# A change to a kernel

A Trainium2 kernel in raw Bass. Each change is traced through the code before it is run; then its result is given, and at the end why.

## The inputs

From the reference program:

~~~python
D_MODEL = 1024
BATCH = 1
SEQ = 2048
DEPTH = 1
DEC_BATCH = 8
DEC_SEQ = 4
PAST_LEN = 2048
PAGE_SIZE = 128
CHUNK = 128
A_GROUPS = 4
A_WIDTH = D_MODEL // 2
A_GROUP_DIM = A_WIDTH // A_GROUPS
HEAD_DIM = 64
B_HEADS = (D_MODEL // 2) // HEAD_DIM
B_KV_HEADS = 2
B_GROUP = B_HEADS // B_KV_HEADS
WINDOW = 128
ROPE_THETA = 10000.0
N_BRANCH = 2
N_GROUPS = 4
EXPERTS_PER_GROUP = 8
N_EXPERTS = N_GROUPS * EXPERTS_PER_GROUP
TOP_K = 2
EXPERT_HIDDEN = D_MODEL // 4
MOE_BLOCK = 128
EPS = 1e-6
Q_WIDTH = B_HEADS * HEAD_DIM
KV_WIDTH = B_KV_HEADS * HEAD_DIM
PROJ_SPLITS = [A_WIDTH, 2 * A_WIDTH, 2 * A_WIDTH + Q_WIDTH, 2 * A_WIDTH + Q_WIDTH + KV_WIDTH, 2 * A_WIDTH + Q_WIDTH + 2 * KV_WIDTH]
PROJ_COLS = 2 * A_WIDTH + Q_WIDTH + 2 * KV_WIDTH + N_BRANCH * D_MODEL
kernel_name = "gated_parallel_chunkmlp_swa_hmoe_step"
_drawn_inputs = setup_inputs
def setup_inputs(seed: int = 0) -> dict:
    key = jax.random.key(seed)
    ks = jax.random.split(key, 32)
    f32 = jnp.float32
    def nrm(k, shape, scale=1.0):
        return jax.random.normal(k, shape, f32) * scale
    L = DEPTH
    D = D_MODEL
    cw = min(WINDOW, PAST_LEN)
    return {
        'x_prompt': nrm(ks[0], (BATCH, SEQ, D)),
        'x_sample': nrm(ks[1], (DEC_BATCH, DEC_SEQ, D)),
        'cache_k': nrm(ks[2], (L, DEC_BATCH, cw, B_KV_HEADS, HEAD_DIM)),
        'cache_v': nrm(ks[3], (L, DEC_BATCH, cw, B_KV_HEADS, HEAD_DIM)),
        'c_prompt': nrm(ks[4], (BATCH, D)),
        'c_sample': nrm(ks[5], (DEC_BATCH, D)),
        'w_ada': nrm(ks[6], (L, D, 6 * D), 0.5 * D ** -0.5),
        'b_ada': nrm(ks[7], (L, 6 * D), 0.02),
        'norm1_g': 1.0 + nrm(ks[8], (L, D), 0.02),
        'w_in': nrm(ks[9], (L, D, PROJ_COLS), D ** -0.5),
        'ln_v_g': 1.0 + nrm(ks[10], (L, A_WIDTH), 0.02),
        'ln_v_b': nrm(ks[11], (L, A_WIDTH), 0.02),
        'w_s': nrm(ks[12], (L, A_GROUPS, CHUNK, CHUNK), CHUNK ** -0.5),
        'b_s': 1.0 + nrm(ks[13], (L, A_GROUPS, CHUNK), 0.02),
        'attn_sinks': nrm(ks[14], (L, B_HEADS), 0.5),
        'w_pa': nrm(ks[15], (L, A_WIDTH, D), A_WIDTH ** -0.5),
        'w_pb': nrm(ks[16], (L, Q_WIDTH, D), Q_WIDTH ** -0.5),
        'w_o': nrm(ks[17], (L, D, D), D ** -0.5),
        'norm2_g': 1.0 + nrm(ks[18], (L, D), 0.02),
        'w_rg': nrm(ks[19], (L, D, N_GROUPS), D ** -0.5),
        'b_rg': nrm(ks[20], (L, N_GROUPS), 0.01),
        'w_re': nrm(ks[21], (L, D, N_EXPERTS), D ** -0.5),
        'b_re': nrm(ks[22], (L, N_EXPERTS), 0.01),
        'w_gate': nrm(ks[23], (L, N_EXPERTS, D, EXPERT_HIDDEN), D ** -0.5),
        'w_up': nrm(ks[24], (L, N_EXPERTS, D, EXPERT_HIDDEN), D ** -0.5),
        'w_down': nrm(ks[25], (L, N_EXPERTS, EXPERT_HIDDEN, D), EXPERT_HIDDEN ** -0.5),
        'normf_g': 1.0 + nrm(ks[26], (D,), 0.02),
    }
def setup_inputs(seed=0):
    import zlib
    import numpy as np
    out = dict(_drawn_inputs(seed))
    spreads = {}
    factors = {'cache_k': 2.884,
     'norm1_g': 2.69,
     'ln_v_g': 2.686,
     'ln_v_b': 2.755,
     'b_s': 8.0,
     'attn_sinks': 63.882,
     'norm2_g': 5.338,
     'b_rg': 8.0,
     'b_re': 8.0,
     'normf_g': 7.669}
    for name, (base, spread) in spreads.items():
        noise = np.random.default_rng([zlib.crc32(name.encode()), seed]).standard_normal(out[name].shape)
        drawn = base * np.exp(spread * noise) if base else spread * noise
        out[name] = __import__('jax').numpy.asarray(drawn.astype(out[name].dtype))
    for name, factor in factors.items():
        out[name] = (out[name] * factor).astype(out[name].dtype)
    return out
~~~

## The kernel

This version passes the check below. Parts that the changes do not touch are left out, as marked.

~~~python
from contextlib import ExitStack
import numpy as np
import concourse.bass as bass
from concourse import mybir
F32 = mybir.dt.float32
F32R = mybir.dt.float32r
I32 = mybir.dt.int32
U32 = mybir.dt.uint32
ALU = mybir.AluOpType
ACT = mybir.ActivationFunctionType
AX_X = mybir.AxisListType.X
P = 128
D = 1024
KD = D // P
SEQ = 2048
PAST = 2048
DEC_B, DEC_T = 8, 4
# ... lines 18 to 20 left out
AW = 512
GROUPS_A = 4
HD = 64
NH = 8
NKV = 2
NC = NH // NKV
WIN = 128
N_GROUPS, PER_GROUP = 4, 8
NE = N_GROUPS * PER_GROUP
# ... lines 30 to 32 left out
MIX_COLS = 2 * AW + NH * HD + 2 * NKV * HD
# ... lines 34 to 40 left out
SHIFT1, SCALE1, GATE1, SHIFT2, SCALE2, GATE2 = range(6)
# ... lines 42 to 75 left out
def program(nc, a, outs):
    stack = ExitStack()
    with stack:
        def dram(name, shape, dt=F32):
            return nc.dram_tensor(name, shape, dt).ap()
# ... lines 81 to 91 left out
        kept = {
            "counts": stack.enter_context(nc.sbuf_tensor("expert_counts", [P, NE], F32)),
# ... lines 94 to 103 stand in the diff
        return ctx.enter_context(nc.sbuf_tensor(name, shape, dt))
    used = []
    def clear():
        nc.clear_and_free_semaphores(used)
        nc.all_engine_barrier()
    ctx.callback(clear)
    def sem(name):
        used.append(nc.alloc_semaphore(name))
        return used[-1]
    return sb, sem
def wait_apart(eng, sem, value, passed):
    eng.wait_ge(sem, value)
# ... lines 116 to 219 stand in the diff
        mod_s = sb("mod_sample", [MS, 2, D])
        u = sb("u_rows", [P, AW])
        v = sb("v_rows", [P, AW])
        ln = sb("ln_rows", [P, 2, AW])
        t1 = sb("rope_cos_part", [P, AW])
        t2 = sb("rope_sin_part", [P, AW])
        qr = sb("q_rotated", [P, NC, NKV, HD])
# ... lines 227 to 230 left out
        sc = sb("scores", [P, NH, 2 * P])
        pT = sb("probs_T", [P, 2 * NH, P])
        obT_f = sb("out_b_T_sample", [P, 4, MS])[:, :, :]
        oa = sb("out_a_rows", [P, AW])
# ... lines 235 to 246 left out
        sink_s = sb("sink_sample", [P, NKV])
        tiny = sb("tiny", [P, 64])
# ... lines 249 to 255 stand in the diff
        k_moved, v_moved = sem("k_moved"), sem("v_moved")
        sumsq, rrms, h_ready = sem("sumsq"), sem("rrms"), sem("h_ready")
        h_turned, hi_ready, lo_ready = sem("h_turned"), sem("h_hi_ready"), sem("h_lo_ready")
        q_done, kv_done, v_done, u_done = sem("q_proj"), sem("kv_proj"), sem("v_proj"), sem("u_proj")
        q_parts, k_parts, qk_rot = sem("q_parts"), sem("k_parts"), sem("qk_rotated")
        vb_ready, v_gelu, u_gelu = sem("vb_ready"), sem("v_gelu"), sem("u_gelu")
# ... lines 262 to 267 left out
        stored_h, stored_oa, stored_ob, stored_kv = sem("stored_h"), sem("stored_oa"), sem("stored_ob"), sem("stored_kv")
        ws_zeroed, ws_ready, ws_turned, wsT_ready = sem("w_s_zeroed"), sem("w_s_ready"), sem("w_s_turned"), sem("w_s_T_ready")
# ... lines 270 to 277 stand in the diff
        cv = mod[:, 1, :].rearrange("p (b d) -> p b d", b=DEC_B)
        ckT = x[:, :].rearrange("p (b r) -> p b r", b=DEC_B)
        HQ = NKV * NC * DEC_T
        q_apart = t1[:, 0:DEC_B * HQ].rearrange("p (b r) -> p b r", b=DEC_B)
        assert 4 * HQ == P and DEC_B == 8
        s_rows = sc[:, 0:2, 0:P + DEC_T]
        pT_s = pT[:, 0:2, :].rearrange("p a b -> p (a b)")
        pT2_s = pT[0:DEC_T, 2:4, :].rearrange("p a b -> p (a b)")
# ... lines 286 to 294 stand in the diff
            sp.dma_start(ln[:, 1, :], a["ln_v_b"][0:1, :].to_broadcast([P, AW])).then_inc(const_in, 16)
            sp.dma_start(mask[:, :, :], a["mask"].rearrange("p (n k) -> p n k", n=2)).then_inc(const_in, 16)
# ... lines 297 to 307 stand in the diff
                sp.dma_start(mask_s[:, :], a["mask_s"]).then_inc(sample_in, 16)
                with nc.allow_non_contiguous_dma(reason="a few small transposed vectors, once"):
                    for g in range(GROUPS_A):
                        sp.dma_start(bs_s[:, g:g + 1], a["b_s"][0, g:g + 1, 0:DEC_T].unsqueeze(2)
                                     .to_broadcast([DEC_B, DEC_T, 1])).then_inc(sample_in, 16)
                    by_head = a["attn_sinks"].rearrange("o (h x) -> (o h) x", x=1)
                    for b in range(4):
                        for g in range(NKV):
                            at = b * HQ + g * NC * DEC_T
                            for j in range(2):
                                sp.dma_start(sink_s[at:at + NC * DEC_T, j:j + 1],
                                             by_head[g * NC:(g + 1) * NC, :].unsqueeze(1).to_broadcast([NC, DEC_T, 1])).then_inc(sample_in, 16)
            def stores(i, m):
                sp.wait_ge(lo_ready, i + 1)
                sp.wait_ge(hi_ready, i + 1)
                for n in range(2):
                    dst = s["hT"][bass.ds(i, 1), :, n * D:(n + 1) * D] if not isinstance(i, int) else s["hT"][i:i + 1, :, n * D:(n + 1) * D]
                    sp.dma_start(dst.rearrange("o p (k m) -> p (o k) m", m=P)[:, :, 0:m], hT[n][:, :, 0:m].bitcast(F32)).then_inc(stored_h, 16)
# ... lines 326 to 387 left out
            sp.wait_ge(stored_h, 32 * (NT + 1))
            sp.wait_ge(stored_oa, 16 * (NT + 1))
# ... lines 390 to 396 stand in the diff
            pool.wait_ge(half_ready, 1)
            def rms_root(i, m):
                wait_apart(pool, sumsq, i + 1, passed)
                pool.tensor_scalar(tiny[0:m, 1:2], tiny[0:m, 0:1], 1.0 / D, EPS, ALU.mult, ALU.add).then_inc(mean_sq, 1)
                pool.wait_ge(mean_sq, i + 1)
                pool.tensor_tensor(tiny[0:m, 2:3], tiny[0:m, 1:2], half[0:m, :], ALU.pow).then_inc(rrms, 1)
            def ln_root(i, m):
                wait_apart(pool, lnr_in, i + 1, passed)
                pool.tensor_scalar(tiny[0:m, 3:4], stats[0:m, 7:8], EPS, None, ALU.add).then_inc(var_eps, 1)
                pool.wait_ge(var_eps, i + 1)
                pool.tensor_tensor(tiny[0:m, 4:5], tiny[0:m, 3:4], half[0:m, :], ALU.pow).then_inc(lnr, 1)
            rms_root(0, P)
            rms_root(1, P)
            pool.wait_ge(ws_zeroed, 3)
            pool.wait_ge(const_in, 16 * 6)
            pool.affine_select(out=ws[:, :, :], in_=ws[:, :, :], compare_op=ALU.is_ge, fill=0.0, base=0,
                               pattern=[[0, GROUPS_A], [-1, P]], channel_multiplier=1).then_inc(ws_ready, 1)
            pool.wait_ge(cache_in, 16 * DEC_B)
            pool.affine_select(out=ws_s[:, :, :], in_=ws_s[:, :, :], compare_op=ALU.is_ge, fill=0.0, base=0,
                               pattern=[[0, GROUPS_A], [-1, MS]], channel_multiplier=1).then_inc(ws_ready, 1)
            with pool.Fori(0, NT - 2) as i:
                ln_root(i, P)
                rms_root(i + 2, P)
            ln_root(NT - 2, P)
            rms_root(S, MS)
            ln_root(NT - 1, P)
            ln_root(S, MS)
        @block.scalar
        def _(act):
# ... lines 426 to 440 left out
            def keep_v(i, first):
                if not first:
                    act.wait_ge(pv_done, i)
                nc.scalar.copy(vv[:, 0, :], vv[:, 1, :]).then_inc(v_moved, 1)
                act.wait_ge(v_moved, i * 2 + 1)
                nc.scalar.copy(vv[:, 1, :], vv[:, 2, :]).then_inc(v_moved, 1)
            def back_probs(i):
                act.wait_ge(p_turned, i + 1)
                for n in (6, 7):
                    last = nc.scalar.copy(pT[:, 4 * n - 16:4 * n - 12, :], ps[n][:, :].rearrange("p (k m) -> p k m", m=P))
                last.then_inc(pT_a, 1)
            def back_out(i):
                act.wait_ge(pv_done, i + 1)
                if not isinstance(i, int) or i > 0:
                    act.wait_ge(stored_ob, i * 16)
                nc.scalar.copy(obT[:, 0, :], ps[4][:, :]).then_inc(obT_hi, 1)
            def values(i, m, first):
                act.wait_ge(kv_done, i + 1)
# ... lines 459 to 467 stand in the diff
                if not first:
                    act.wait_ge(k_moved, i)
                nc.scalar.copy(kT[:, 1, 0:m], ps[1][:, 0:m]).then_inc(kT_ready, 1)
            def gelu_u(i, m, first):
# ... lines 472 to 478 stand in the diff
                    act.wait_ge(stored_oa, i * 16)
                view = lambda t: t.rearrange("p (k m) -> p k m", m=P)[:, :, 0:m]
                nc.scalar.copy(view(oaT[:, 0, :]), view(ps[2][:, :])).then_inc(oaT_hi, 1)
            def softmax(i):
                for h in range(NH):
                    act.wait_ge(maxed, i * 2 + 1 + h // 4)
                    last = nc.scalar.activation(sc[:, h, :], sc[:, h, :], ACT.Exp, scale=HD ** -0.5,
                                                bias=tiny[:, 16 + h:17 + h], accum_out=tiny[:, 32 + h:33 + h])
# ... lines 487 to 493 stand in the diff
                if first:
                    act.wait_ge(ws_turned, 1)
                    nc.scalar.copy(wsT[:, :, :], ps[6][:, :].rearrange("p (g i) -> p g i", i=P)).then_inc(wsT_ready, 1)
                    nc.scalar.copy(wsT_s[:, :, :], ps[7][0:MS, 0:4 * MS].rearrange("p (g i) -> p g i", i=MS)).then_inc(wsT_ready, 1)
# ... lines 498 to 500 left out
                gelu_u(i, P, first)
                high(i + 1, m_next)
# ... lines 503 to 510 stand in the diff
            with act.Fori(1, NT - 2) as i:
# ... lines 512 to 533 left out
        def _(dve):
            def norm(i, m, g):
                dve.wait_ge(rrms, i + 1)
                nc.vector.scalar_tensor_tensor(out=x[0:m, :], in0=x[0:m, :], scalar=tiny[0:m, 2:3], in1=g[0:m, 0, :],
                                               op0=ALU.mult, op1=ALU.mult).then_inc(d_norm, 1)
                dve.wait_ge(d_norm, i + 1)
                nc.vector.tensor_tensor(x[0:m, :], x[0:m, :], g[0:m, 1, :], ALU.add).then_inc(h_ready, 1)
# ... lines 541 to 566 left out
            def keys(i, m, c):
# ... lines 568 to 570 left out
                nc.vector.tensor_tensor(kr[0:m, :], t1[0:m, 0:128], t2[0:m, 0:128], ALU.add).then_inc(qk_rot, 1)
            def norm_v(i, m, c, between=None):
                dve.wait_ge(v_gelu, i + 1)
# ... lines 574 to 578 left out
                nc.vector.tensor_scalar(v[0:m, :], v[0:m, :], stats[0:m, 6:7], tiny[0:m, 4:5], ALU.subtract, ALU.mult).then_inc(d_front, 1)
# ... lines 580 to 583 left out
                dve.wait_ge(d_front, c.next())
# ... lines 585 to 590 stand in the diff
                    at = slice(g * P, (g + 1) * P)
                    last = nc.vector.scalar_tensor_tensor(out=oa[0:m, at], in0=ps[3][0:m, at], scalar=b[0:m, g:g + 1],
                                                          in1=u[0:m, at], op0=ALU.add, op1=ALU.mult)
                last.then_inc(oa_ready, 1)
            def low_a(i, m):
                dve.wait_ge(oaT_hi, i + 1)
                view = lambda t: t.rearrange("p (k m) -> p k m", m=P)[:, :, 0:m]
                nc.vector.tensor_tensor(view(oaT[:, 1, :]), view(ps[2][:, :]), view(oaT[:, 0, :]).bitcast(F32),
                                        ALU.subtract).then_inc(oaT_lo, 1)
# ... lines 600 to 635 left out
            def low_b(i):
                dve.wait_ge(obT_hi, i + 1)
                nc.vector.tensor_tensor(obT[:, 1, :], ps[4][:, :], obT[:, 0, :].bitcast(F32), ALU.subtract).then_inc(obT_lo, 1)
            def tile(i, mask_i, first=False, m_next=P, g_next=mod):
# ... lines 640 to 644 left out
                norm(i + 1, m_next, g_next)
# ... lines 646 to 648 left out
                low(i + 1, m_next)
# ... lines 650 to 658 stand in the diff
                tile(i, mask[:, 1, :])
# ... lines 660 to 671 left out
            for g in range(NKV):
                half = slice(g * HD, (g + 1) * HD)
                own = q_apart[half, :, g * NC * DEC_T:(g + 1) * NC * DEC_T].rearrange("p b (c t) -> p c b t", c=NC)
                nc.vector.tensor_copy(own, qT[half, :, 0:MS].rearrange("p c (b t) -> p c b t", b=DEC_B)).then_inc(smp_dve, 1)
# ... lines 676 to 708 left out
            nc.vector.tensor_tensor(view(obT[:, 1, :]), obT_f, view(obT[:, 0, :]).bitcast(F32), ALU.subtract).then_inc(obT_lo, 1)
        @block.tensor
        def _(pe):
            ident = kept["ident"]
            def turn(out, src, m=P):
                return nc.tensor.transpose(out, src, ident[0:m, 0:m])
            def turn_h(i, m, first=False):
                pe.wait_ge(h_ready, i + 1)
# ... lines 717 to 719 left out
                for k in range(KD):
                    last = turn(ps[k // 4][:, (k % 4) * P:(k % 4) * P + m], x[0:m, k * P:(k + 1) * P], m)
                last.then_inc(h_turned, 1)
            def project(bank, at, n, m, ks=range(KD)):
                for k in ks:
# ... lines 725 to 742 stand in the diff
                            t = 2 * h + j
                            last = turn(ps[4 + t // 4][:, (t % 4) * P:(t % 4 + 1) * P], sc[:, h, j * P:(j + 1) * P])
                    last.then_inc(p_turned, 1)
                pe.wait_ge(qk_rot, i + 1)
                for c in range(NC):
                    turn(ps[0][:, c * P:c * P + m], qr[0:m, c, :, :].rearrange("p g d -> p (g d)"), m)
                turn(ps[1][:, 0:m], kr[0:m, :], m).then_inc(qk_turned, 1)
                if first:
                    pe.wait_ge(ws_ready, 2)
                    for g in range(GROUPS_A):
                        turn(ps[6][:, g * P:(g + 1) * P], ws[:, g, :])
                    for g in range(GROUPS_A):
                        last = turn(ps[7][0:MS, g * MS:(g + 1) * MS], ws_s[:, g, :], MS)
# ... lines 756 to 763 stand in the diff
                    for j in range(2):
                        for g in range(NKV):
                            heads = pT[:, 2 * NC * g:2 * NC * (g + 1), :].rearrange("p (h j) q -> p h j q", j=2)[:, :, j, :]
# ... lines 767 to 773 stand in the diff
                if first:
# ... lines 775 to 779 left out
            def turn_cache():
                pe.wait_ge(cache_in, 16 * (DEC_B + 2))
                for n in range(2):
                    for b in range(4):
                        last = turn(ps[6 + n][:, b * P:(b + 1) * P], ck[:, 4 * n + b, :])
                    last.then_inc(smp_turned, 1)
# ... lines 786 to 792 stand in the diff
                    last = nc.tensor.matmul(ps[4 + h // 2][:, (h % 2) * 2 * P:(h % 2 + 1) * 2 * P],
# ... lines 794 to 796 left out
            def turn_a(i, m):
                pe.wait_ge(oa_ready, i + 1)
# ... lines 799 to 804 stand in the diff
            scores(0, True)
# ... lines 806 to 820 left out
            for b in range(DEC_B):
                rows = slice(b % 4 * HQ, (b % 4 + 1) * HQ)
                nc.tensor.matmul(ps[4 + b // 4][rows, 0:P], q_apart[:, b, :], ckT[:, b, :], start=True, stop=True,
                                 tile_position=(0, b % 4 * HQ))
# ... lines 825 to 841 left out
def gate_a(nc, a, s, kept, sem, ps, weights, shared):
    with ExitStack() as ctx:
        sb = lambda name, shape, dt=F32: ctx.enter_context(nc.sbuf_tensor(name, shape, dt))
        w, raw, raw_in, raw_hi, raw_lo = weights
# ... lines 846 to 849 left out
        R = 1 + DEC_B
        PARTS = (GATE1, SHIFT2, SCALE2, GATE2)
# ... lines 852 to 860 left out
        tanhed, ma_ready, pb_ready = sem("ga_tanh"), sem("ga_ma"), sem("ga_pb_rows")
        stored_ma, stored_pb = (sem("ga_st_ma0"), sem("ga_st_ma1")), (sem("ga_st_pb0"), sem("ga_st_pb1"))
        wc_in, c_ready, ada_done = (sem("ga_wc_in0"), sem("ga_wc_in1")), sem("ga_c_now"), sem("ga_ada")
        bias_in, ada_rows, ada_scaled, ada_stored = sem("ga_bias_in"), sem("ga_ada_rows"), sem("ga_ada_scaled"), sem("ga_ada_stored")
        passed = sem("ga_waits_passed")
        shared.update(gated=gated, pa_done=pa_done, pb_done=pb_done, tanhed=tanhed, ma_ready=ma_ready, pb_ready=pb_ready,
                      stored_ma=stored_ma, stored_pb=stored_pb, ada_rows=ada_rows, ada_stored=ada_stored)
        def slices():
# ... lines 869 to 958 left out
        def on_vector(dve):
# ... lines 960 to 962 left out
            def condition(i, k, half, before):
                if before is not None:
                    wait_apart(dve, ada_done, before, passed)
                nc.vector.tensor_copy(c_now[half][:, :], kept["c_t"][:, bass.ds(k, 1), :].rearrange("p o r -> p (o r)")).then_inc(c_ready, 1)
# ... lines 967 to 985 left out
            for half in range(2):
                dve.wait_ge(ada_done, NT - 1 + half)
                at = slice(half * 512, (half + 1) * 512)
                for j in range(4):
                    rows = slice(32 * j, 32 * j + R)
                    nc.vector.tensor_tensor(sums[rows, at], ps[6 + half][rows, :], sums[rows, at], ALU.add).then_inc(ada_rows, 1)
            dve.wait_ge(ada_rows, 8)
            rows = slice(32 * PARTS.index(SCALE2), 32 * PARTS.index(SCALE2) + R)
# ... lines 994 to 996 left out
        def on_tensor(pe):
# ... lines 998 to 1021 left out
            def condition(i, half, landed, first=False, last=False):
                pe.wait_ge(wc_in[half], landed)
                pe.wait_ge(c_ready, i + 1)
                for j in range(4):
                    done = nc.tensor.matmul(ps[6 + half][32 * j:32 * j + R, :], c_now[half][:, :], wc[half][:, j, :],
                                            start=first, stop=last, tile_position=(0, 32 * j))
                done.then_inc(ada_done, 1)
# ... lines 1029 to 1041 left out
def gate_b(nc, a, s, kept, sem, ps, weights, shared, small, ready, early):
    with ExitStack() as ctx:
        sb = lambda name, shape, dt=F32: ctx.enter_context(nc.sbuf_tensor(name, shape, dt))
        KW = 2 * KD
        w, raw, raw_in, raw_hi, raw_lo = weights
# ... lines 1047 to 1050 left out
        mT = [sb(f"merged_T_{n}", [P, D], F32R) for n in ("hi", "lo")]
# ... lines 1052 to 1060 left out
        before = sb("before", [P, P])
# ... lines 1062 to 1075 left out
        const_in, tables_in, setup = sem("gb_const"), sem("gb_tables"), sem("gb_setup")
        h_in, m_in, x_in = sem("gb_h_in"), sem("gb_m_in"), sem("gb_x_in")
        gated, tanhed, merged = sem("gb_gate"), sem("gb_tanh"), sem("gb_merged")
# ... lines 1079 to 1083 left out
        chosen, ranked, slot_ready = sem("gb_chosen"), sem("gb_ranked"), sem("gb_slots")
# ... lines 1085 to 1247 left out
        def on_vector(dve):
# ... lines 1249 to 1283 left out
            def norm(i, m, g):
                dve.wait_ge(root, i + 1)
                nc.vector.scalar_tensor_tensor(out=h2[0:m, :], in0=x[0:m, :], scalar=tb[0:m, 2:3], in1=g[0:m, 1, :],
                                               op0=ALU.mult, op1=ALU.mult).then_inc(h2_step, 1)
                dve.wait_ge(h2_step, i + 1)
                nc.vector.tensor_tensor(h2[0:m, :], h2[0:m, :], g[0:m, 2, :], ALU.add).then_inc(h2_ready, 1)
# ... lines 1290 to 1379 left out
        def on_tensor(pe):
            ident = kept["ident"]
# ... lines 1382 to 1395 left out
            def turn(i, m, src, bank, done):
                for k in range(KD):
                    last = nc.tensor.transpose(ps[bank + k // 4][:, (k % 4) * P:(k % 4) * P + m], src[0:m, k * P:(k + 1) * P], ident[0:m, 0:m])
                last.then_inc(done, 1)
# ... lines 1400 to 1511 left out
            last = nc.tensor.matmul(ps[7][0:1, k * P:(k + 1) * P], f[:, 2 + k:3 + k], kept["ident"][:, :], start=True, stop=True)
        last.then_inc(moved, 1)
    return lists, ends_i, rest, on_vector, on_tensor
def late_rows(ring, spare):
    slot = lambda n: ring[:, n * GU:(n + 1) * GU].rearrange("p (k d) -> p k d", d=D)
    gates = [slot(1)[:, k, :] for k in range(3)]
    rows = [slot(n)[:, k, :] for n in (0, 2, 3) for k in range(4)] + [spare[:, k, :] for k in range(NT + 1 - 12)]
    return (lambda at, m: rows[at][0:m, :]), gates
def experts(nc, a, s, kept, sb, sem, ps, ring, downs, listing, ready, outs):
# ... lines 1521 to 1523 left out
    xT = [[sb(f"gathered_T{n}_{part}", [P, KD, P], F32R) for part in ("hi", "lo")] for n in range(2)]
# ... lines 1525 to 1528 left out
    hT = [sb(f"hidden_T{n}", [P, 2, P]) for n in range(2)]
# ... lines 1530 to 1532 left out
    w_in, d_in = ready["w_in"], ready["d_in"]
    w_ready, d_ready = sem("e_w_ready"), sem("e_down_ready")
    idx_in, x_in = [sem(f"e_idx_in{n}") for n in range(4)], (sem("e_x_in0"), sem("e_x_in1"))
    x_turned, xT_hi, xT_lo = sem("e_x_turned"), sem("e_xT_hi"), sem("e_xT_lo")
    w_hi, w_lo = sem("e_w_hi"), sem("e_w_lo")
    gu, tanhed, silued, h_ready, h_turned, hT_ready = [sem(f"e_{n}") for n in ("gate_up", "tanh", "silu", "h", "h_turned", "hT")]
    down, y_out, stored = sem("e_down"), sem("e_y_out"), (sem("e_stored0"), sem("e_stored1"))
    rec_in = [sem(f"e_rec_in{n}") for n in range(5)]
    x1_in, gates_in = sem("e_x1_in"), sem("e_gates_in")
    NB, NX, NS = 4, 8, 12
    g_in, out_stored, late_in = [sem(f"c_pairs_in{k}") for k in range(NB)], sem("c_stored"), [sem(f"c_x1_in{k}") for k in range(2)]
    paired, weighted, summed = sem("c_paired"), sem("c_weighted"), sem("c_summed")
    sumsq, mean, root, done = sem("c_sumsq"), sem("c_mean"), sem("c_root"), sem("c_done")
# ... lines 1546 to 1566 left out
        at = field * P + b
# ... lines 1568 to 1592 left out
        def expert(g, slot, first=False):
# ... lines 1594 to 1627 left out
        for at in range(NX, NT + 1):
# ... lines 1629 to 1646 left out
        def gather(b, slot, landed, first=False):
# ... lines 1648 to 1840 left out
        def norm(i, m):
            dve.wait_ge(root, i + 1)
            nc.vector.scalar_tensor_tensor(out=xc(i, m), in0=xc(i, m), scalar=t[0:m, i % NB, 2:3], in1=gf[0:m, :],
                                           op0=ALU.mult, op1=ALU.mult).then_inc(done, 1)
# ... lines 1845 to 1852 left out
        ident = kept["ident"]
        pe.wait_ge(ready["lists"], 1)
        def turn(b, par, n):
            pe.wait_ge(x_in[par], n * 16 + 16)
            if not isinstance(b, int) or b > 0:
                pe.wait_ge(xT_lo, b)
            for k in range(KD):
                last = nc.tensor.transpose(ps[k // 4][:, (k % 4) * P:(k % 4 + 1) * P], xg[:, par, k * P:(k + 1) * P], ident[:, :])
            last.then_inc(x_turned, 1)
# ... lines 1862 to 1930 left out
def finish(nc, a, s, kept, outs):
    with ExitStack() as ctx:
        sb, sem = tools(nc, ctx)
        ps = banks(nc, ctx, "fin")
# ... lines 1935 to 1937 left out
        ready["w_in"], ready["d_in"] = [sem(f"e_w_in{n}") for n in range(RING)], [sem(f"e_down_in{n}") for n in range(RING)]
# ... lines 1939 to 1950 left out
                lo, hi = [gates.enter_context(nc.sbuf_tensor(f"w_{m}_{n}", [P, KD, D], F32R)) for n in ("lo", "hi")]
# ... lines 1952 to 1958 left out
        with nc.sbuf_tensor("late_x1", [P, NT + 1 - 12, D], F32) as ready["spare_rows"]:
# ... lines 1960 to 1963 left out
        block = ctx.enter_context(nc.Block())
        @block.sync
        def _(sp):
            g[0](sp)
            b[0](sp)
            e[0](sp)
        @block.gpsimd
        def _(pool):
            g[1](pool)
            b[1](pool)
            e[1](pool)
        @block.scalar
        def _(act):
            g[2](act)
            b[2](act)
            e[2](act)
        @block.vector
        def _(dve):
            g[3](dve)
            b[3](dve)
            list_vector(dve)
            e[3](dve)
        @block.tensor
        def _(pe):
            g[4](pe)
            b[4](pe)
            list_tensor(pe)
            e[4](pe)
# ... lines 1992 to 1994 left out
_OUTS = [(1, SEQ, D), (DEC_B, DEC_T, D), (1, 1, WIN, NKV, HD), (1, 1, WIN, NKV, HD), (1, DEC_B, DEC_T, NKV, HD),
# ... lines 1996 to 2004 left out
        a[n.split("_", 1)[1]] = nc.dram_tensor(n, v.shape, mybir.dt.from_np(v.dtype), kind="ExternalInput").ap()
    outs = [nc.dram_tensor(f"out_{i}", shape, F32, kind="ExternalOutput").ap() for i, shape in enumerate(_OUTS)]
# ... lines 2007 to 2009 left out
~~~

## The check

Each version is built for the chip and then run in the instruction-level simulator with its race detector on. The run must end, and the outputs must be finite and agree with the reference within bounds. A version can fail by a data race, a semaphore race, a deadlock, NaN or inf, wrong values, a read of memory that it has not written, or a refusal by the build. The simulator fills memory that was never written with NaN and refuses most reads of bytes that still belong to an earlier tile.

## Change 1, to the kernel above

~~~diff
--- before.py
+++ after.py
@@ -94,10 +94,7 @@
             "ident": stack.enter_context(nc.sbuf_tensor("identity", [P, P], F32)),
             "c_t": stack.enter_context(nc.sbuf_tensor("silu_c_T", [P, KD, 1 + DEC_B], F32)),
         }
-        with ExitStack() as weights_a:
-            wa = [weights_a.enter_context(nc.sbuf_tensor(f"w_mix_{x}", [P, KD, MIX_COLS], F32R)) for x in ("hi", "lo")]
-            condition(nc, a, s, kept, wa)
-            sweep_mixers(nc, a, s, kept, wa, outs)
+        sweep_mixers(nc, a, s, kept, outs)
         finish(nc, a, s, kept, outs)
 def tools(nc, ctx):
     def sb(name, shape, dt=F32):
@@ -116,104 +113,24 @@
     eng.sem_inc(passed, 1)
 def banks(nc, ctx, name):
     return [ctx.enter_context(nc.psum_tensor(f"{name}{n}", [P, 512], F32)) for n in range(8)]
-def condition(nc, a, s, kept, wa):
-    CH = 256
-    NCH = 2 * D // CH
-    assert NCH == KD and (SHIFT1, SCALE1) == (0, 1)
-    BUFS = 4
-    with ExitStack() as ctx:
-        sb, sem = tools(nc, ctx)
-        ps = banks(nc, ctx, "cond")
-        R = 1 + DEC_B
-        c_rows = sb("c_rows", [R, D])
-        c_tanh = sb("c_tanh", [R, D])
-        c_t = kept["c_t"]
-        w = sb("w_ada_ring", [P, BUFS, KD, CH])
-        rows = sb("ada_sums", [R, 2 * D])
-        gains = sb("gain_rows", [R, D])
-        raw = sb("w_mix_raw", [P, 2, MIX_COLS])
-        c_in, ident_in, b_in, raw_in0, raw_in1 = [sem(n) for n in ("c_in", "ident_in", "b_ada_in", "raw_in0", "raw_in1")]
-        w_in, raw_in = [sem(f"w_ada_in{n}") for n in range(BUFS)], (raw_in0, raw_in1)
-        tanhed, silued, turned, c_ready, summed, row_ready, stored = [
-            sem(n) for n in ("c_tanhed", "c_silued", "c_turned", "c_t_ready", "ada_summed", "ada_row", "ada_stored")]
-        hi_ready, lo_ready = sem("w_hi_ready"), sem("w_lo_ready")
-        block = ctx.enter_context(nc.Block())
-        @block.sync
-        def _(sp):
-            sp.dma_start(c_rows[0:1, :], a["c_prompt"]).then_inc(c_in, 16)
-            sp.dma_start(c_rows[1:R, :], a["c_sample"]).then_inc(c_in, 16)
-            sp.dma_start(kept["ident"][:, :], a["ident"]).then_inc(ident_in, 16)
-            for n in range(NCH):
-                if n == BUFS:
-                    sp.dma_start(rows[:, :], a["b_ada"][0:1, 0:2 * D].to_broadcast([R, 2 * D])).then_inc(b_in, 16)
-                    sp.dma_start(gains[:, :], a["norm1_g"][0:1, :].to_broadcast([R, D])).then_inc(b_in, 16)
-                if n >= BUFS:
-                    sp.wait_ge(summed, n - BUFS + 1)
-                sp.dma_start(w[:, n % BUFS, :, :],
-                             a["w_ada"][0, :, n * CH:(n + 1) * CH].rearrange("(k p) c -> p k c", p=P)).then_inc(w_in[n % BUFS], 16)
-            sp.wait_ge(row_ready, NCH + 1)
-            sp.dma_start(s["ada"][:, 0:2 * D], rows[:, :]).then_inc(stored, 16)
-            sp.wait_ge(stored, 16)
-        @block.gpsimd
-        def _(pool):
-            for k in range(KD):
-                if k >= 2:
-                    pool.wait_ge(lo_ready, k - 1)
-                pool.dma_start(raw[:, k % 2, :], a["w_in"][0, k * P:(k + 1) * P, 0:MIX_COLS]).then_inc(raw_in[k % 2], 16)
-        @block.scalar
-        def _(act):
-            act.wait_ge(c_in, 32)
-            nc.scalar.activation(c_tanh[:, :], c_rows[:, :], ACT.Tanh, scale=0.5).then_inc(tanhed, 1)
-            for k in range(KD):
-                act.wait_ge(raw_in[k % 2], 16 * (k // 2 + 1))
-                nc.scalar.copy(wa[0][:, k, :], raw[:, k % 2, :]).then_inc(hi_ready, 1)
-        @block.vector
-        def _(dve):
-            dve.wait_ge(tanhed, 1)
-            nc.vector.scalar_tensor_tensor(out=c_rows[:, :], in0=c_tanh[:, :], scalar=1.0, in1=c_rows[:, :],
-                                           op0=ALU.add, op1=ALU.mult).then_inc(silued, 1)
-            dve.wait_ge(turned, 1)
-            nc.vector.tensor_scalar(c_t[:, :, :], ps[0][:, 0:KD * R].rearrange("p (k r) -> p k r", r=R), 0.5, None,
-                                    ALU.mult).then_inc(c_ready, 1)
-            dve.wait_ge(b_in, 32)
-            for n in range(NCH):
-                dve.wait_ge(hi_ready, n + 1)
-                nc.vector.tensor_tensor(wa[1][:, n, :], raw[:, n % 2, :], wa[0][:, n, :].bitcast(F32),
-                                        ALU.subtract).then_inc(lo_ready, 1)
-                dve.wait_ge(summed, n + 1)
-                at = slice(n * CH, (n + 1) * CH)
-                nc.vector.tensor_tensor(rows[:, at], ps[1 + n % 2][0:R, 0:CH], rows[:, at], ALU.add).then_inc(row_ready, 1)
-            dve.wait_ge(row_ready, NCH)
-            part = rows[:, SCALE1 * D:(SCALE1 + 1) * D]
-            nc.vector.scalar_tensor_tensor(out=part, in0=part, scalar=1.0, in1=gains[:, :],
-                                           op0=ALU.add, op1=ALU.mult).then_inc(row_ready, 1)
-        @block.tensor
-        def _(pe):
-            pe.wait_ge(silued, 1)
-            pe.wait_ge(ident_in, 16)
-            for k in range(KD):
-                last = nc.tensor.transpose(ps[0][:, k * R:(k + 1) * R], c_rows[:, k * P:(k + 1) * P],
-                                           kept["ident"][0:R, 0:R])
-            last.then_inc(turned, 1)
-            pe.wait_ge(c_ready, 1)
-            for n in range(NCH):
-                pe.wait_ge(w_in[n % BUFS], 16 * (n // BUFS + 1))
-                if n >= 2:
-                    pe.wait_ge(row_ready, n - 1)
-                for k in range(KD):
-                    last = nc.tensor.matmul(ps[1 + n % 2][0:R, 0:CH], c_t[:, k, :], w[:, n % BUFS, k, :],
-                                            start=(k == 0), stop=(k == KD - 1))
-                last.then_inc(summed, 1)
 def three(pe, out, left, right, first=True, last=True):
     nc_mm = pe.matmul
     nc_mm(out, left[0], right[0], start=first, stop=False)
     nc_mm(out, left[1], right[0], start=False, stop=False)
     return nc_mm(out, left[0], right[1], start=False, stop=last)
-def sweep_mixers(nc, a, s, kept, wa, outs):
+def sweep_mixers(nc, a, s, kept, outs):
     k_prompt, v_prompt, k_sample, v_sample, chunk_v = outs[2:]
     with ExitStack() as ctx:
         sb, sem = tools(nc, ctx)
         ps = banks(nc, ctx, "mix")
+        with nc.sbuf_tensor("w_mix_raw", [P, KD, MIX_COLS], F32) as w_raw:
+            pass
+        w_lo = sb("w_mix_lo", [P, KD, MIX_COLS], F32R)
+        with nc.sbuf_tensor("w_ada_slices", [P, KD - 1, 2 * D], F32) as w_ada:
+            pass
+        w_hi = sb("w_mix_hi", [P, KD, MIX_COLS], F32R)
+        assert (KD - 1) * 2 * D <= KD * MIX_COLS
+        wa = (w_hi, w_lo)
         x = sb("x_rows", [P, D])
         hT = [sb(f"hT_{n}", [P, KD, P], F32R) for n in ("hi", "lo")]
         mod = sb("mod_prompt", [P, 2, D])
@@ -249,7 +166,7 @@
         stats = sb("ln_stats", [P, 8])
         half = sb("minus_half", [P, 1])
         sq = sb("squares", [P, D])
-        x_in, rope_in, const_in, mod_in = sem("x_in"), sem("rope_in"), sem("const_in"), sem("mod_in")
+        x_in, rope_in, const_in = sem("x_in"), sem("rope_in"), sem("const_in")
         sample_in = sem("sample_consts_in")
         d_front, d_back, d_norm = sem("dve_front_steps"), sem("dve_back_steps"), sem("dve_norm_steps")
         mean_sq, var_eps, half_ready = sem("mean_sq"), sem("var_eps"), sem("half_ready")
@@ -270,8 +187,20 @@
         cache_in, vnew_in = sem("cache_in"), sem("v_new_in")
         smp_turned, smp_scored, smp_dve, smp_max, smp_out = [sem(f"sample_{n}") for n in ("turned", "pe", "dve", "max", "out")]
         passed = sem("waits_passed")
+        c_in, ident_in, bias_in, zeroed = sem("c_in"), sem("ident_in"), sem("b_ada_in"), sem("cond_zeroed")
+        ada_in, raw_in = [sem(f"w_ada_in{k}") for k in range(KD)], [sem(f"w_mix_in{k}") for k in range(KD)]
+        c_tanhed, c_silued, c_turned, c_ready = sem("c_tanhed"), sem("c_silued"), sem("c_turned"), sem("c_t_ready")
+        ada_summed, ada_rows, ada_stored, spread, mod_ready = sem("ada_summed"), sem("ada_rows"), sem("ada_stored"), sem("mod_spread"), sem("mod_ready")
+        w_hi_ready, w_lo_ready = sem("w_hi_ready"), sem("w_lo_ready")
         block = ctx.enter_context(nc.Block())
         S = NT
+        R = 1 + DEC_B
+        assert (SHIFT1, SCALE1) == (0, 1)
+        c_rows, c_tanh = [pT[0:R, n * KD:(n + 1) * KD, :].rearrange("p k m -> p (k m)") for n in range(2)]
+        c_wide = qr[:, :, :, :].rearrange("p c g d -> p (c g d)")[:, 0:KD * 32].rearrange("p (k r) -> p k r", r=32)
+        ada, gains = oa, u
+        chosen = t1[:, :].rearrange("p (j m) -> p j m", j=4)
+        slices = [w_ada[:, k, :] for k in range(KD - 1)] + [sc[:, :, :].rearrange("p h k -> p (h k)")]
         def tok(ap, i, m):
             return ap[bass.ds(i * P, m), :] if not isinstance(i, int) else ap[i * P:i * P + m, :]
         ck = mod[:, 0, :].rearrange("p (b d) -> p b d", b=DEC_B)
@@ -286,9 +215,20 @@
         v_new = pT[0:DEC_T, 4:12, :]
         @block.sync
         def _(sp):
+            sp.dma_start(c_rows[0:1, :], a["c_prompt"]).then_inc(c_in, 16)
+            sp.dma_start(c_rows[1:R, :], a["c_sample"]).then_inc(c_in, 16)
+            sp.dma_start(kept["ident"][:, :], a["ident"]).then_inc(ident_in, 16)
+            for k in range(KD):
+                sp.dma_start(slices[k], a["w_ada"][0, k * P:(k + 1) * P, 0:2 * D]).then_inc(ada_in[k], 16)
             sp.dma_start(x[:, :], a["x_prompt"][0, 0:P, :]).then_inc(x_in, 16)
-            sp.dma_start(mod[:, 0, :], s["ada"][0:1, SCALE1 * D:(SCALE1 + 1) * D].to_broadcast([P, D])).then_inc(mod_in, 16)
-            sp.dma_start(mod[:, 1, :], s["ada"][0:1, SHIFT1 * D:(SHIFT1 + 1) * D].to_broadcast([P, D])).then_inc(mod_in, 16)
+            sp.wait_ge(zeroed, 4)
+            for j in range(4):
+                rows = slice(32 * j, 32 * j + R)
+                sp.dma_start(ada[rows, :], a["b_ada"][0:1, j * 512:(j + 1) * 512].to_broadcast([R, 512])).then_inc(bias_in, 16)
+                if j >= 2:
+                    sp.dma_start(gains[rows, :], a["norm1_g"][0:1, (j - 2) * 512:(j - 1) * 512].to_broadcast([R, 512])).then_inc(bias_in, 16)
+            for k in range(KD):
+                sp.dma_start(w_raw[:, k, :], a["w_in"][0, k * P:(k + 1) * P, 0:MIX_COLS]).then_inc(raw_in[k], 16)
             sp.dma_start(rope[:, :], a["rope"][0:P, :]).then_inc(rope_in, 16)
             sp.dma_start(ws[:, :, :], a["w_s"][0].rearrange("g i j -> i g j")).then_inc(const_in, 16)
             sp.dma_start(ln[:, 0, :], a["ln_v_g"][0:1, :].to_broadcast([P, AW])).then_inc(const_in, 16)
@@ -297,11 +237,15 @@
             sp.dma_start(sink[:, :], a["attn_sinks"][0:1, :].to_broadcast([P, NH])).then_inc(const_in, 16)
             with nc.allow_non_contiguous_dma(reason="a few small transposed vectors, once"):
                 sp.dma_start(bs[:, :], a["b_s"][0].rearrange("g i -> i g")).then_inc(const_in, 16)
+            sp.wait_ge(ada_rows, 2)
+            for j in range(4):
+                sp.dma_start(s["ada"][:, j * 512:(j + 1) * 512], ada[32 * j:32 * j + R, :]).then_inc(ada_stored, 16)
             def sample_constants():
                 sp.wait_ge(ws_zeroed, 1)
                 for b in range(DEC_B):
                     at = slice(b * DEC_T, (b + 1) * DEC_T)
                     sp.dma_start(ws_s[at, :, at], a["w_s"][0, :, 0:DEC_T, 0:DEC_T].rearrange("g i j -> i g j")).then_inc(cache_in, 16)
+                sp.wait_ge(ada_stored, 64)
                 for n, part in enumerate((SCALE1, SHIFT1)):
                     sp.dma_start(mod_s[:, n, :], s["ada"][1:1 + DEC_B, part * D:(part + 1) * D].unsqueeze(1)
                                  .to_broadcast([DEC_B, DEC_T, D])).then_inc(sample_in, 16)
@@ -390,7 +334,16 @@
             sp.wait_ge(stored_ob, 16 * (NT + 1))
         @block.gpsimd
         def _(pool):
+            pool.memset(c_wide, 0.0).then_inc(zeroed, 1)
+            pool.memset(ada[:, :], 0.0).then_inc(zeroed, 1)
+            pool.memset(gains[:, :], 0.0).then_inc(zeroed, 1)
+            pool.memset(t1[:, :], 0.0).then_inc(zeroed, 1)
             pool.memset(half[:, :], -0.5).then_inc(half_ready, 1)
+            pool.wait_ge(half_ready, 1)
+            for j in range(4):
+                pool.wait_ge(zeroed, 4 + j)
+                pool.memset(chosen[32 * j:32 * j + 1, j, :], 1.0).then_inc(zeroed, 1)
+            pool.wait_ge(zeroed, 8)
             pool.memset(ws_s[:, :, :], 0.0).then_inc(ws_zeroed, 1)
             pool.memset(kT[:, 0, :], 0.0).then_inc(ws_zeroed, 1)
             pool.memset(vv[:, 0:2, :], 0.0).then_inc(ws_zeroed, 1)
@@ -459,9 +412,9 @@
                 if not first:
                     act.wait_ge(v_moved, i * 2)
                 nc.scalar.copy(vv[0:m, 2, :], ps[2][0:m, 128:256]).then_inc(vb_ready, 1)
-            def gelu_v(i, m):
+            def gelu_v(i, m, bank=3):
                 act.wait_ge(v_done, i + 1)
-                nc.scalar.activation(v[0:m, :], ps[3][0:m, :], ACT.Gelu_apprx_tanh).then_inc(v_gelu, 1)
+                nc.scalar.activation(v[0:m, :], ps[bank][0:m, :], ACT.Gelu_apprx_tanh).then_inc(v_gelu, 1)
             def turned(i, m, first):
                 act.wait_ge(qk_turned, i + 1)
                 nc.scalar.copy(qT[:, :, 0:m], ps[0][:, :].rearrange("p (k m) -> p k m", m=P)[:, :, 0:m]).then_inc(qT_ready, 1)
@@ -472,7 +425,7 @@
                 act.wait_ge(u_done, i + 1)
                 if not first:
                     act.wait_ge(oa_ready, i)
-                nc.scalar.activation(u[0:m, :], ps[2][0:m, :], ACT.Gelu_apprx_tanh).then_inc(u_gelu, 1)
+                nc.scalar.activation(u[0:m, :], ps[5 if first else 2][0:m, :], ACT.Gelu_apprx_tanh).then_inc(u_gelu, 1)
             def out_a(i, m, first):
                 act.wait_ge(oa_turned, i + 1)
                 if not first:
@@ -487,7 +440,7 @@
                 last = nc.scalar.activation(tiny[:, 40:48], tiny[:, 24:32], ACT.Exp).then_inc(probs, 1)
             def tile(i, first=False, m_next=P):
                 values(i, P, first)
-                gelu_v(i, P)
+                gelu_v(i, P, 4 if first else 3)
                 if not first:
                     back_probs(i - 1)
                 turned(i, P, first)
@@ -503,8 +456,22 @@
                 out_a(i, P, first)
                 softmax(i)
                 keep_k(i)
+            def high_w(k):
+                act.wait_ge(raw_in[k], 16)
+                nc.scalar.copy(w_hi[:, k, :], w_raw[:, k, :]).then_inc(w_hi_ready, 1)
+            act.wait_ge(c_in, 32)
+            nc.scalar.activation(c_tanh, c_rows, ACT.Tanh, scale=0.5).then_inc(c_tanhed, 1)
             square(0, P)
+            act.wait_ge(ada_summed, 1)
+            for k in range(2):
+                high_w(k)
+            for n, (part, j) in enumerate(((0, 2), (0, 3), (1, 0), (1, 1))):
+                act.wait_ge(spread, n + 1)
+                nc.scalar.copy(mod[:, part, (j % 2) * 512:(j % 2 + 1) * 512], ps[4 + j][:, :]).then_inc(mod_ready, 1)
+            high_w(2)
             high(0, P, True)
+            for k in range(3, KD):
+                high_w(k)
             square(1, P)
             tile(0, True)
             square(2, P)
@@ -585,6 +552,8 @@
                 nc.vector.tensor_tensor(v[0:m, :], v[0:m, :], ln[0:m, 1, :], ALU.add).then_inc(ln_ready, 1)
                 c.all()
             def out_a(i, m, b):
+                if isinstance(i, int) and i == 0:
+                    dve.wait_ge(ada_stored, 64)
                 dve.wait_ge(mixed, i + 1)
                 dve.wait_ge(u_gelu, i + 1)
                 for g in range(GROUPS_A):
@@ -650,9 +619,43 @@
                 softmax(i, mask_i, 0)
                 low_a(i, P)
                 softmax(i, mask_i, 1)
-            dve.wait_ge(mod_in, 32)
-            norm(0, P, mod)
+            def low_w(k):
+                dve.wait_ge(w_hi_ready, k + 1)
+                nc.vector.tensor_tensor(w_lo[:, k, :], w_raw[:, k, :], w_hi[:, k, :].bitcast(F32), ALU.subtract).then_inc(w_lo_ready, 1)
+            dve.wait_ge(c_tanhed, 1)
+            nc.vector.scalar_tensor_tensor(out=c_rows, in0=c_tanh, scalar=1.0, in1=c_rows, op0=ALU.add, op1=ALU.mult).then_inc(c_silued, 1)
+            dve.wait_ge(zeroed, 4)
+            dve.wait_ge(c_turned, 1)
+            by_k = ps[0][:, 0:KD * R].rearrange("p (k r) -> p k r", r=R)
+            nc.vector.tensor_scalar(c_wide[:, :, 0:R], by_k, 0.5, None, ALU.mult).then_inc(c_ready, 1)
+            nc.vector.tensor_scalar(kept["c_t"][:, :, :], by_k, 0.5, None, ALU.mult).then_inc(c_ready, 1)
+            dve.wait_ge(bias_in, 16 * 6)
+            dve.wait_ge(ada_summed, 1)
+            nc.vector.tensor_tensor(ada[:, :], ps[7][:, :], ada[:, :], ALU.add).then_inc(ada_rows, 1)
+            dve.wait_ge(ada_rows, 1)
+            scales = slice(64, P)
+            nc.vector.scalar_tensor_tensor(out=ada[scales, :], in0=ada[scales, :], scalar=1.0, in1=gains[scales, :],
+                                           op0=ALU.add, op1=ALU.mult).then_inc(ada_rows, 1)
+            low_w(0)
+            dve.wait_ge(rrms, 1)
+            for n in range(2):
+                dve.wait_ge(spread, n + 1)
+                at = slice(n * 512, (n + 1) * 512)
+                last = nc.vector.scalar_tensor_tensor(out=x[:, at], in0=x[:, at], scalar=tiny[:, 2:3], in1=ps[6 + n][:, :],
+                                                      op0=ALU.mult, op1=ALU.mult)
+            last.then_inc(d_norm, 1)
+            dve.wait_ge(d_norm, 1)
+            for n in range(2):
+                dve.wait_ge(spread, n + 3)
+                at = slice(n * 512, (n + 1) * 512)
+                last = nc.vector.tensor_tensor(x[:, at], x[:, at], ps[4 + n][:, :], ALU.add)
+            last.then_inc(h_ready, 1)
+            for k in range(1, 3):
+                low_w(k)
             low(0, P)
+            for k in range(3, KD):
+                low_w(k)
+            dve.wait_ge(mod_ready, 4)
             dve.wait_ge(const_in, 16 * 6)
             tile(0, mask[:, 0, :], first=True)
             with dve.Fori(1, NT - 1) as i:
@@ -725,18 +728,27 @@
                     last = three(nc.tensor, ps[bank][0:m, 0:n], (hT[0][:, k, 0:m], hT[1][:, k, 0:m]),
                                  (wa[0][:, k, at:at + n], wa[1][:, k, at:at + n]), k == 0, k == KD - 1)
                 return last
+            def project_by_slices():
+                pe.wait_ge(mod_ready, 4)
+                for k in range(KD):
+                    pe.wait_ge(w_lo_ready, k + 1)
+                    for bank, at, n, done in ((3, 2 * AW, 512, q_done), (2, 2 * AW + 512, 256, kv_done), (4, AW, 512, v_done), (5, 0, 512, u_done)):
+                        last = three(nc.tensor, ps[bank][:, 0:n], (hT[0][:, k, :], hT[1][:, k, :]),
+                                     (w_hi[:, k, at:at + n], w_lo[:, k, at:at + n]), k == 0, k == KD - 1)
+                        if k == KD - 1:
+                            last.then_inc(done, 1)
             def tile(i, m, first=False):
                 pe.wait_ge(hi_ready, i + 1)
                 pe.wait_ge(lo_ready, i + 1)
-                if not first:
+                if first:
+                    project_by_slices()
+                else:
                     pe.wait_ge(oa_ready, i)
-                project(3, 2 * AW, 512, m).then_inc(q_done, 1)
-                if not first:
+                    project(3, 2 * AW, 512, m).then_inc(q_done, 1)
                     pe.wait_ge(oaT_lo, i)
-                project(2, 2 * AW + 512, 256, m).then_inc(kv_done, 1)
-                pe.wait_ge(q_parts, i + 1)
-                project(3, AW, 512, m).then_inc(v_done, 1)
-                if not first:
+                    project(2, 2 * AW + 512, 256, m).then_inc(kv_done, 1)
+                    pe.wait_ge(q_parts, i + 1)
+                    project(3, AW, 512, m).then_inc(v_done, 1)
                     pe.wait_ge(weighed, i)
                     for h in range(NH):
                         for j in range(2):
@@ -756,8 +768,8 @@
                     last.then_inc(ws_turned, 1)
                 pe.wait_ge(k_parts, i + 1)
                 pe.wait_ge(vb_ready, i + 1)
-                project(2, 0, 512, m, range(0, 4))
-                if not first:
+                if not first:
+                    project(2, 0, 512, m, range(0, 4))
                     pe.wait_ge(pT_a, i)
                     pe.wait_ge(pT_d, i)
                     pe.wait_ge(v_moved, i * 2)
@@ -767,7 +779,7 @@
                             last = nc.tensor.matmul(ps[4][g * HD:(g + 1) * HD, :].rearrange("p (h q) -> p h q", h=NC),
                                                     vv[:, j, g * HD:(g + 1) * HD], heads, start=(j == 0), stop=(j == 1))
                     last.then_inc(pv_done, 1)
-                project(2, 0, 512, m, range(4, KD)).then_inc(u_done, 1)
+                    project(2, 0, 512, m, range(4, KD)).then_inc(u_done, 1)
                 if m == MS:
                     turn_cache()
                 pe.wait_ge(ln_ready, i + 1)
@@ -786,7 +798,10 @@
             def scores(i, first):
                 pe.wait_ge(qT_ready, i + 1)
                 pe.wait_ge(kT_ready, i + 1)
-                if not first:
+                if first:
+                    pe.wait_ge(v_gelu, 1)
+                    pe.wait_ge(u_gelu, 1)
+                else:
                     pe.wait_ge(obT_lo, i)
                 for h in (0, 4, 1, 5, 2, 6, 3, 7):
                     g, c = h // NC, h % NC
@@ -799,6 +814,22 @@
                 for k in range(4):
                     last = turn(ps[2][:, k * P:k * P + m], oa[0:m, k * P:(k + 1) * P], m)
                 last.then_inc(oa_turned, 1)
+            pe.wait_ge(c_silued, 1)
+            pe.wait_ge(ident_in, 16)
+            for k in range(KD):
+                last = turn(ps[0][:, k * R:(k + 1) * R], c_rows[:, k * P:(k + 1) * P], R)
+            last.then_inc(c_turned, 1)
+            pe.wait_ge(c_ready, 1)
+            for k in range(KD):
+                pe.wait_ge(ada_in[k], 16)
+                for j in range(4):
+                    last = nc.tensor.matmul(ps[7][32 * j:32 * j + 32, :], c_wide[:, k, :], slices[k][:, j * 512:(j + 1) * 512],
+                                            start=(k == 0), stop=(k == KD - 1), tile_position=(0, 32 * j))
+            last.then_inc(ada_summed, 1)
+            pe.wait_ge(ada_rows, 2)
+            pe.wait_ge(zeroed, 8)
+            for j in (2, 3, 0, 1):
+                nc.tensor.matmul(ps[4 + j][:, :], chosen[:, j, :], ada[:, :], start=True, stop=True).then_inc(spread, 1)
             turn_h(0, P, True)
             tile(0, P, True)
             turn_h(1, P)
~~~

### Trace

1. The diff, hunk by hunk.
 - `program`: `condition` and the `weights_a` pair go; `sweep_mixers(nc, a, s, kept, outs)` remains.
 - Sweep head: `w_raw` is released and `w_lo` allocated; `w_ada` is released and `w_hi` allocated.
 - Semaphores: `mod_in` goes; about thirty arrive (`zeroed`, `ada_in[8]`, `raw_in[8]`, `spread`, `mod_ready` and others).
 - Aliases: `c_rows`/`c_tanh` in `pT`, `c_wide` in `qr`, `ada` = `oa`, `gains` = `u`, `chosen` in `t1`, slice 7 in `sc`.
 - SP: loads of c, ident, w_ada, biases, gains and w_in; four stores to `s["ada"]`; a wait `ada_stored` 64.
 - Pool: four zero memsets, four memsets of 1.0.
 - ACT: tanh, `high_w`, four copies into `mod`; `gelu_v` reads bank 4 and `gelu_u` bank 5 on the first tile.
 - DVE: silu, `c_wide`, `c_t`, ada sums, norm 0 out of PSUM, `low_w`; `out_a` waits `ada_stored`.
 - PE: condition matmuls in bank 7, spread into 6, 7, 4, 5; `project_by_slices`; `scores` waits the gelus.

2. Overlapped weights. MIX_COLS = 1024 + 512 + 256 = 1792. `w_raw` and `w_lo` each take 8·1792·4 = 57344 bytes per partition; `w_ada` takes 7·2048·4 = 57344, the same as `w_hi`. With stack allocation `w_raw` coincides with `w_lo` and `w_ada` with `w_hi`. The sweep's total is unchanged, since `wa` previously lived beside it. Does `w_hi` overwrite live `w_ada`? `high_w(0)` follows `act.wait_ge(ada_summed, 1)`, carried by the last condition matmul, and each matmul waited for `ada_in[k]`. Closed.

3. In-place `low_w(k)`: reads `w_raw[:, k]` and `w_hi[:, k]`, writes `w_lo[:, k]` on `w_raw`'s own bytes. Both views start together with step 1, and a two-input fp32 `tensor_tensor` has only the 1× mode by the Trainium skill's VectorE page, so no split halves arise. ACT's read of the slice is complete at `w_hi_ready` k+1. For k = 0, 3, 7 the waits are 1, 4, 8, matching eight increments. The bytes read under the name `w_raw` were written under that name by `raw_in[k]`'s DMA.

4. c path. `pT` is [128, 16, 128]; `c_rows` is blocks 0:8 and `c_tanh` blocks 8:16, rows 0:9. Two DMAs give `c_in` 32. Tanh, then DVE after `c_tanhed`, then PE after `c_silued` and `ident_in`. Bank 0 holds 72 columns. DVE waits `zeroed` 4 and `c_turned`, and writes `c_wide[:, :, 0:9]`; columns 9:32 keep zero. `c_ready` rises twice; the wait for 1 covers `c_wide`. Does PE's later write of bank 0 meet DVE's second read, for `c_t`? PE first waits `ada_rows` 2 and `h_ready` 1, both on later instructions of the same FIFO DVE queue. Closed.

5. Pool counts. Memsets of `c_wide`, `ada`, `gains`, `t1` give 1 to 4. The loop waits 4, 5, 6, 7 and raises to 8. The fifth increment cannot come before 4 has been observed, so SP's and DVE's waits for 4 are unambiguous. The starts 0, 32, 64, 96 of `chosen` lie on quadrants.

6. Condition sums. Four groups in bank 7 each write 32 rows at 32j with `start` at k = 0. The Trainium skill's PSUM page puts a zero region at bank × quadrant, so the starts do not clear one another. All 128 rows are written, because `c_wide` has 32 columns, so `ps[7][:, :]` is fully defined. Slice 7 is `sc`, 8·256 = 2048 elements, as needed. `bias_in`: four bias plus two gain DMAs = 96 = `16 * 6`. Rows 64:128 hold scale (j = 2, 3), whose gain columns are (j−2)·512. Unfilled rows of `gains` are zero, giving (0+1)·0 = 0. The multiply waits for `ada_rows` 1.

7. Spread. `chosen[:, j, :]` has 1 on row 32j, so the output is the prompt's row of block j on every partition. Order 2, 3, 0, 1 puts scale in banks 6, 7 and shift in 4, 5. Bank 7 is overwritten only after `ada_rows` 2. ACT copies with (0,2), (0,3), (1,0), (1,1) at `spread` 1 to 4: `mod` part 0 scale, part 1 shift, as `norm` reads them. DVE reads `ps[6 + n]` at n+1 and `ps[4 + n]` at n+3. Correct halves.

8. Could ACT's copy and DVE's norm collide on one bank? Both can start on bank 6 after `spread` 1, and nothing orders them. Both are reads; no bytes change. The Trainium skill's PSUM page says two engines reading one bank × quadrant at once raise `PSUM_COLLISION` on silicon. Whether the simulator's detector counts two reads is not shown. This suspicion stays open as the main risk; a read pair is not an ordinary data race.

9. Norm 0. `x` is rewritten after `rrms` 1, which follows ACT's `square(0)` and thus `x_in`. `d_norm` rises once and 1 is waited for; later `norm(i)` raises to i+1. `h_ready` reaches 1. `scalar_tensor_tensor` has a single PSUM tensor, which is legal.

10. Deadlock walk. ACT: tanh, square 0, `ada_summed`, `high_w` 0 and 1, `spread` 1–4, `high_w(2)`, `high(0)`. DVE before `h_ready` needs `w_hi_ready` 1, `rrms` 1 and `spread`, among others; PE's spread needs `ada_rows` 2, produced before `low_w(0)`. DVE then needs `w_hi_ready` 2 and 3, both ahead of `high(0)`. After `low(0)`, slices 3–7 flow. SP's `ada_rows` 2 wait follows every load needed for it. Pool's `rms_root(1)` waits for `square(1)`, as no earlier consumer needs what follows it. No cycle.

11. `project_by_slices`. Groups interleave in banks 3, 2, 4, 5, each its own bank, `start` at k = 0. Banks 4 and 5 were read by ACT (`mod_ready` 4 waited) and by DVE (before `h_ready`, hence before `lo_ready` 1). Each done semaphore rises once at k = 7. `gelu_v` reads bank 4 and `gelu_u` bank 5, matching AW = v and 0 = u columns.

12. Dropped waits. `q_parts` is skipped when first; bank 3 is next written by the mixing matmuls, after `qk_rot` and `ln_ready`, which DVE raises after the q work feeding `qr`. Banks 6 and 7 take the `ws` turns only after `mod_ready` 4 and DVE's norm. `scores(0)` rewrites bank 4 onwards after `v_gelu` 1 and `u_gelu` 1. ACT runs `gelu_u(0)` before `high(1)`, so PE's `turn_h(1)` ahead of scores does not trap it. The line where mixing waits for `wsT_ready` is left out.

13. Alias endings. `t1` and `qr` are rewritten by DVE only after `spread` 4, when PE has finished with them. `u` is rewritten after `u_done`, long after `ada_rows` 2. `oa` is rewritten by `out_a(0)` after `ada_stored` 64, four stores of 16. `pT` and `sc` are rewritten after the condition. `mod_s` reads `s["ada"]` after the same 64, and columns j·512 fit SHIFT then SCALE.

14. Weighing. No ordering gap with a write, no unwritten read, no cycle and no value error was found. The riskiest new access is `w_hi` over `w_ada`, closed by `act.wait_ge(ada_summed, 1)`. What remains is the read pair of step 8, and the release-then-reuse allocation. The forecast is a pass.

Verdict before the run: it passes the check (chance of passing: 79 in 100).

### Result

The version failed with a data race.

~~~text
PsumBankConflict: PSUM bank conflict (core 0): Activation READ(mix6) and the earlier DVE READ(mix6) both use PSUM bank 6, partitions 0-31, and nothing orders them: the earlier instruction is DVE instruction #7 and engine Activation is only synchronized with DVE instructions through #5.
Prior Instruction I-624 : DVE TensorScalarPtr wait:S[mod_spread]>=1 out=[dt.float32@x_rows_set:[[1024, 128], [1, 512]]] in=[dt.float32@x_rows_set:[[1024, 128], [1, 512]], dt.float32@tiny_set+2:[[64, 128], [1, 1]], dt.float32@mix6_set:[[512, 128], [1, 512]]] op0=AluOpType.mult reverse0=False op1=AluOpType.mult reverse1=False apply_transpose=False is_tensor_scalar_addr=False is_scalar_tensor_tensor=True is_tensor_tensor_scan=False negate_second_output=False 
Current Instruction I-331 : ACT TensorCopy wait:S[mod_spread]>=1 out=[dt.float32@mod_prompt_set:[[2048, 128], [1, 512]]] in=[dt.float32@mix6_set:[[512, 128], [1, 512]]]  update:S[mod_ready]++1
~~~

## Trying a fix

Step 8 found it: ACT's copy of `mix6` (I-331) and DVE's norm 0 (I-624, DVE #7) both wait only for `spread` 1. ACT, through PE, knows DVE only to #5. Banks 7, 4 and 5 repeat the pair; DVE must follow `mod_ready`.

~~~diff
--- before.py
+++ after.py
@@ -640,5 +640,5 @@
             dve.wait_ge(rrms, 1)
             for n in range(2):
-                dve.wait_ge(spread, n + 1)
+                dve.wait_ge(mod_ready, n + 1)
                 at = slice(n * 512, (n + 1) * 512)
                 last = nc.vector.scalar_tensor_tensor(out=x[:, at], in0=x[:, at], scalar=tiny[:, 2:3], in1=ps[6 + n][:, :],
@@ -647,5 +647,5 @@
             dve.wait_ge(d_norm, 1)
             for n in range(2):
-                dve.wait_ge(spread, n + 3)
+                dve.wait_ge(mod_ready, n + 3)
                 at = slice(n * 512, (n + 1) * 512)
                 last = nc.vector.tensor_tensor(x[:, at], x[:, at], ps[4 + n][:, :], ALU.add)
~~~

ACT raises `mod_ready` after its reads of banks 6, 7, 4 and 5, in the order in which DVE takes them, and each copy itself waited for `spread`, so PE's writes stay ordered before DVE. No count changes. ACT needs only `ada_summed`, the raw slices and `spread` before the copies, none behind norm 0, so no cycle arises. The main risk is a later fault in the first tile, which the early stop hid. Chance of passing: 80 in 100.

The patched version passed the check.

The run confirms that `mod_ready` orders the two readers; the patched version was not run on a chip. The patch cures the fault, taking each bank in turn, and gives up overlap: norm 0 now also stands behind `high_w(1)` and ACT's copies into `mod`; it stood behind `high_w(0)` already, through `low_w(0)`. "ACT needs only" omits `act.wait_ge(c_in, 32)` and whatever `square(0, P)` waits for, whose lines are left out. "both wait only for `spread` 1" omits `dve.wait_ge(rrms, 1)`, which does not order the pair. No other place needs mending.

## Why change 1 failed

The rule comes from both the message and the Trainium skill's PSUM page: two engines on one bank × quadrant must be ordered, two reads included. Before the change norm 0 read `mod` in SBUF after `mod_in` 32, so no PSUM bank was shared. A chip would be harmed if the reads overlapped: the page measured status 1004 and mostly wrong data for colliding readers.

The trace in hindsight. Step 8 cited the deciding rule, then left the case open with "Both are reads; no bytes change" and "a read pair is not an ordinary data race". The check lists a data race among its failures, and the simulator reports such a pair as one. Step 14 then claimed no ordering gap with a write, a narrower test than the rule, and forecast a pass.

Step 7 checked the halves correctly but did not compare the two readers. The release-then-reuse allocation left as a risk in step 14 stands unchanged in the patched version, so the check did not object to it.

To carry over. When a change lets two engines access one PSUM bank × quadrant, look for something that orders their accesses, even if both only read and even if they touch different bytes; a shared wait on the producing matmul orders neither against the other.
